# A change to a kernel

A Trainium2 kernel in Tile. Each change is traced through the code before it is run; then its result is given, and at the end why.

## The inputs

From the reference program:

~~~python
D_MODEL = 1024
BATCH = 1
SEQ = 512
DEPTH = 2
CTX_LEN = 256
GRID_W = 64
HEAD_DIM = 64
MIX_DIM = D_MODEL
NORM_EPS = 1e-6
RWKV_HEADS = D_MODEL // 4 // HEAD_DIM
RWKV_DIM = RWKV_HEADS * HEAD_DIM
RWKV_W_LORA = 64
RWKV_A_LORA = 64
RWKV_G_LORA = 128
RWKV_COLS = 3 * RWKV_DIM + 2 * RWKV_W_LORA + 2 * RWKV_A_LORA + RWKV_G_LORA
RWKV_GN_EPS = 64e-5
MLA_HEADS = D_MODEL // 2 // HEAD_DIM
MLA_NOPE = 64
MLA_ROPE = 32
MLA_V = HEAD_DIM
MLA_QK = MLA_NOPE + MLA_ROPE
MLA_Q_RANK = D_MODEL // 2
MLA_KV_RANK = D_MODEL // 4
MLA_DIM = MLA_HEADS * MLA_V
MLA_COLS = MLA_Q_RANK + MLA_KV_RANK + MLA_ROPE
Q_BLOCK = 128
ROPE_BASE = 10000.0
MLSTM_HEADS = D_MODEL // 4 // HEAD_DIM
MLSTM_QK = HEAD_DIM // 2
MLSTM_V = HEAD_DIM
MLSTM_DIM = MLSTM_HEADS * MLSTM_V
MLSTM_CHUNK = 64
GATE_SOFTCAP = 15.0
MLSTM_COLS = 2 * MLSTM_HEADS * MLSTM_QK + 2 * MLSTM_DIM + 4 * MLSTM_HEADS
IN_COLS = RWKV_COLS + MLA_COLS + MLSTM_COLS
FFN_HIDDEN = -(-8 * D_MODEL // (3 * 256)) * 256
~~~

The reference program's inputs, by name, type and shape:

~~~text
x: float32 [1, 512, 1024]
c: float32 [1, 1024]
ctx: float32 [1, 256, 1024]
c_ctx: float32 [1024]
mod_w: float32 [2, 1024, 6144]
mod_b: float32 [2, 6144]
norm1_g: float32 [2, 1024]
norm2_g: float32 [2, 1024]
w_in: float32 [2, 1024, 2736]
w_out: float32 [2, 1024, 1024]
ffn_w_in: float32 [2, 1024, 5632]
ffn_w_out: float32 [2, 2816, 1024]
rwkv_mu: float32 [2, 1152]
rwkv_w0: float32 [2, 2, 256]
rwkv_w2: float32 [2, 2, 64, 256]
rwkv_a0: float32 [2, 2, 256]
rwkv_a2: float32 [2, 2, 64, 256]
rwkv_g2: float32 [2, 128, 256]
rwkv_k_k: float32 [2, 256]
rwkv_k_a: float32 [2, 256]
rwkv_r_k: float32 [2, 4, 64]
rwkv_ln_g: float32 [2, 256]
rwkv_ln_b: float32 [2, 256]
mla_q_norm_g: float32 [2, 512]
mla_w_uq: float32 [2, 512, 768]
mla_kv_norm_g: float32 [2, 256]
mla_w_ukv: float32 [2, 256, 1024]
mla_q_qknorm_g: float32 [2, 96]
mla_k_qknorm_g: float32 [2, 96]
mlstm_conv_w: float32 [2, 3, 256]
mlstm_conv_b: float32 [2, 256]
mlstm_i_b: float32 [2, 2, 4]
mlstm_f_b: float32 [2, 2, 4]
mlstm_norm_g: float32 [2, 256]
~~~

## The kernel

This version passes the check below. Parts that the changes do not touch are left out, as marked.

~~~python
import math
from contextlib import ExitStack
from itertools import chain
import numpy as np
import concourse.bass as bass
import concourse.tile as tile
from concourse import mybir
from concourse._compat import with_exitstack
F32 = mybir.dt.float32
F32R = mybir.dt.float32r
I32 = mybir.dt.int32
AF = mybir.ActivationFunctionType
ALU = mybir.AluOpType
AX = mybir.AxisListType
PSUM = bass.MemoryType.PSUM
LZ = 3
GATES = (13, 13)
REST = ((15, 13, 14, 9, 10, 11, 12, 16, 17, 18, 19, 20, 21, 8), (15, 16, 17, 18, 19, 13, 14, 9, 10, 11, 12, 20, 21, 8),
        (13, 14, 15, 9, 10, 11, 12, 16, 17, 18, 19, 8, 20, 21))
KNOB = ('g0g0', 'a1v0')
AHEAD = 3
QN = 2
EB = 6
POST = (0, 0, 0, 0, 0)
POSTA = (1, 1, 1, 1, 1, 1, 1, 0)
YS = 0
FI = 3
MP = ((0, .4), (-1, 0))
HEN = (1, 0, 0)
PACE = ((-1, 0), (-14.2, 2.9))
DRAM = bass.MemoryType.DRAM
P = 128
D = 1024
KD = D // P
TL, TC = 512, 256
T = TL + TC
NT = T // P
DEPTH = 2
FH = 2816
KF = FH // P
PARTS = (8, 7, 7)
EPS = 1e-6
GN_EPS = 64e-5
CDEC = 0.5 * math.exp(-0.5)
QK_SCALE = 96.0 ** -0.5
MAGIC = float(0x5F3759DF)
N_IN = 22
COLS = {}
# ... lines 49 to 54 left out
N_COL = _n
MOD_PE = [m for k in range(5) for m in (k, KD + k)]
MOD_DVE = [(0, m) for m in range(48) if m not in MOD_PE] + [(1, m) for m in range(48)]
FIRST = (0, 1, 2, 5, 3, 6, 4, 7)
def constants():
    f = np.float32
    c = {}
    i = np.arange(P)
    ident = np.eye(P, dtype=f)
    c["c_id"] = np.stack([ident, ident[::-1]], 1)
    c["c_sel"] = np.concatenate([np.ones((P, 1), f), (i[:, None] // 64 == np.arange(2)).astype(f)], 1)
    s, t = np.arange(64)[:, None], np.arange(64)[None, :]
    masks = np.zeros((2, 2, P, 2, 64), f)
    for d in range(2):
# ... lines 69 to 75 left out
    c["c_maskn"] = np.tile(-0.5 * (s > t), (2, 1)).astype(f)
    lev = [(s // l == t // l) & (s % l < l // 2) & (t % l >= l // 2) for l in (32, 64)]
    c["c_lev"] = np.tile(np.stack(lev, 1), (2, 1, 1)).astype(f)
    c["c_pmk"] = np.stack([(i % 4 == 2 * (i // 32 % 2) + h) for h in range(2)], 1).astype(f)
    c["c_hrow"] = (np.arange(4)[:, None, None] == 2 * np.arange(2)[None, :, None] + i[None, None, :] // 64).astype(f)
    c["c_kb"] = np.stack([np.where(i // 64 == j, -0.5, 1.0) for j in range(2)], 1).astype(f)
    c["c_r64"] = np.tile((np.arange(256) % 64 != 0).astype(f), (P, 1))
    j, q = i[:, None], i[None, :]
    c["c_tri"] = np.stack([(j <= q), (j >= q)], 1).astype(f)
    c["c_qsel"] = (i[:, None] // 32 == np.arange(4)).astype(f)
    inv = np.power(f(10000.0), -np.arange(8, dtype=f) / f(8))
    tok = np.arange(TL)
    ang = np.concatenate([(tok // 64).astype(f)[:, None] * inv, (tok % 64).astype(f)[:, None] * inv], 1)
    cos, sin = np.cos(ang).astype(f), np.sin(ang).astype(f)
    rope = np.concatenate([cos, cos, -sin, sin], 1)
    c["c_rope"] = rope.reshape(4, P, 64).transpose(1, 0, 2).copy()
# ... lines 92 to 96 left out
    def cm(w, width=P):
        *b, K, M = w.shape
        w = w.reshape(*b, K // P, P, M // width, width)
        n = len(b)
        return np.ascontiguousarray(w.transpose(*range(n), n + 2, n + 1, n, n + 3))
    def km(w):
        *b, K, M = w.shape
        n = len(b)
        return np.ascontiguousarray(w.reshape(*b, K // P, P, M).transpose(*range(n), n + 1, n, n + 2))
# ... lines 106 to 117 left out
    def heads(v, axis):
        s = v.shape
        v = v.reshape(*s[:axis], 2, 2, 64, *s[axis + 1:])
        return np.swapaxes(v, axis, axis + 1).reshape(s)
# ... lines 122 to 140 left out
    row = np.concatenate([a["mla_q_qknorm_g"][:, 64:], a["mla_k_qknorm_g"][:, 64:], gb], 1)
# ... lines 142 to 149 left out
def trunk(ctx, tc, I, out, dbg=None):
    nc = tc.nc
    pe, ve, ac, gp, sp = nc.tensor, nc.vector, nc.scalar, nc.gpsimd, nc.sync
    cst = ctx.enter_context(tc.tile_pool(name="cst", bufs=1))
    wp = ctx.enter_context(tc.tile_pool(name="wp", bufs=2))
    hp = ctx.enter_context(tc.tile_pool(name="hp", bufs=8))
    sm = ctx.enter_context(tc.tile_pool(name="sm", bufs=2))
    dr = ctx.enter_context(tc.tile_pool(name="dr", bufs=1, space=DRAM))
    def dump(name, ap):
        if dbg is not None and name in dbg:
            gp.dma_start(out=dbg[name], in_=ap)
    def const(name, pool=None):
        t = (pool or cst).tile(list(I[name].shape), F32, name=name, tag=name, bufs=1)
        sp.dma_start(out=t, in_=I[name])
        return t
    cT = const("cT")
    modb = const("mod_b")
    cols = const("cols")
    idj = const("c_id")
    sel = const("c_sel")
    ident, flip = idj[:, 0], idj[:, 1]
    ones1, hsel = sel[:, 0:1], sel[:, 1:3]
    one128 = cst.tile([P, P], F32, name="one128")
    gp.memset(one128, 1.0)
    def col(l, name, j=0, n=1):
        a = COLS[name][0] + j
        return cols[:, l, a:a + n]
    def rsqrt(dst, src, w, tag):
        t = sm.tile([P, 24], F32, name="nwt" + tag, bufs=1)[:, :w]
        ve.tensor_scalar(dst.bitcast(I32), src.bitcast(I32), -0.5, MAGIC, ALU.mult, ALU.add)
        ve.tensor_tensor(t, dst, dst, ALU.mult)
        ve.tensor_tensor(t, t, src, ALU.mult)
        ve.scalar_tensor_tensor(t, t, -10.0 / 3, t, ALU.add, ALU.mult)
        ve.scalar_tensor_tensor(dst, t, 5.0, dst, ALU.add, ALU.mult)
        ve.tensor_tensor(t, dst, dst, ALU.mult)
        ve.scalar_tensor_tensor(t, t, -0.5 * 9 / 64 * 3 / 8, src, ALU.mult, ALU.mult)
        return ve.scalar_tensor_tensor(dst, t, 1.5 * 3 / 8, dst, ALU.add, ALU.mult)
    def split(hi, lo, src, en=ve):
        ac.activation(hi, src, AF.Copy)
        return en.tensor_tensor(lo, src, hi.bitcast(F32), ALU.subtract)
    def weight(src, k, m, en=ve):
        raw = wp.tile([P, 1024], F32, name="wr", bufs=2)[:, :k * m].rearrange("p (k m) -> p k m", m=m)
        hi = wp.tile([P, 1024], F32R, name="wh", bufs=2)[:, :k * m].rearrange("p (k m) -> p k m", m=m)
        lo = wp.tile([P, 1024], F32R, name="wl", bufs=2)[:, :k * m].rearrange("p (k m) -> p k m", m=m)
        sp.dma_start(out=raw, in_=src)
        split(hi, lo, raw, en)
        return hi, lo
    def pages(n, order=None):
        t = {k: hp.tile([P, 2, T], F32R, name="hpage") for k in order or range(n)}
        return [(t[k][:, 0], t[k][:, 1]) for k in range(n)]
    def mm3(o, a, b, start, stop):
        pe.matmul(o, a[0], b[0], start=start, stop=False)
        pe.matmul(o, a[0], b[1], start=False, stop=False)
        pe.matmul(o, a[1], b[0], start=False, stop=stop)
    KORD = (0, 1, 6, 7, 2, 3, 4, 5)
    def spans(nt):
        return ((0, TL), (TL, nt)) if nt > TL else ((0, nt),)
    def gemm(pool, parts, act, ranges, order=None):
        kl = [(h, lo, j, k0 + j) for h, lo, k0 in parts for j in order or range(h.shape[1])]
        for a, b in ranges:
            ps = pool.tile([P, 512], F32, name="gm")[:, :b - a]
            for i, (h, lo, j, k) in enumerate(kl):
                for n, (x, y) in enumerate(((h, 0), (h, 1), (lo, 0))):
                    pe.matmul(ps, x[:, j], act[k][y][:, a:b], start=(i == 0 and n == 0),
                              stop=(i == len(kl) - 1 and n == 2))
            yield ps, a, b
    def gemm_both(pools, ws, act, order):
        o = [[(f()[:, :b - a], a, b) for f, (a, b) in zip(fs, spans(T))] for fs in pools]
        for i, k in enumerate(order):
            for ps, ((h, lo, _),) in zip(o, ws):
                for n, (x, y) in enumerate(((h, 0), (h, 1), (lo, 0))):
                    for p, a, b in ps:
                        pe.matmul(p, x[:, k], act[k][y][:, a:b], start=(i == 0 and n == 0),
                                  stop=(i == KD - 1 and n == 2))
        return o
    sc = cst.tile([P, KD, 2], F32, name="sc")
# ... lines 226 to 228 left out
    mods = [cst.tile([P, 48, 2], F32, name=f"mod{l}") for l in range(DEPTH)]
    gains = [cst.tile([P, 2, KD, 2], F32, name=f"gain{l}") for l in range(DEPTH)]
    def mod_pe(k, wk, bufs, pool):
        w = wk.tile([P, KD, 2 * P], F32, name="wm", bufs=bufs)
        sp.dma_start(out=w, in_=I["mod_p"][k])
        pt = pool.tile([P, 512], F32, name="mps", bufs=2)
# ... lines 235 to 237 left out
        row = wk.tile([2, 2 * P], F32, name="mrow")
# ... lines 239 to 246 left out
    def silu_rows(wk, pm):
        cb = wk.tile([P, 2, D], F32, name="cB", bufs=1)
        t = wk.tile([P, 2, D], F32, name="cT2", bufs=1)
        for s in range(2):
            for j in range(0, KD, 4):
                ps = pm.tile([P, 512], F32, name="psm")
                for i in range(4):
                    pe.transpose(ps[:, i * P:(i + 1) * P], sc[:, j + i, s:s + 1].to_broadcast([P, P]), ident)
                ac.activation(cb[:, s, j * P:(j + 4) * P], ps, AF.Copy)
        return cb, t
    def mod_dve(l, m, cb, t, wk, bufs):
        w = wk.tile([P, D], F32, name="wd", bufs=bufs)
        md = sp.dma_start(out=w, in_=I["mod_d"][MOD_DVE.index((l, m))])
        for s in ((1, 0) if l == 0 or m < 16 else (0,)):
            ve.tensor_tensor_reduce(out=t[:, s], in0=w, in1=cb[:, s], scale=1.0, scalar=modb[:, l, m:m + 1],
                                    op0=ALU.mult, op1=ALU.add, accum_out=mods[l][:, m, s:s + 1])
        return md
    def gain(l, which, a=0, b=KD):
        n = 1 if l == DEPTH - 1 and which == 1 else 2
        s = mods[l][:, 24 * which + 8 + a:24 * which + 8 + b, :n]
        g = col(l, ("g1", "g2")[which], a, b - a).unsqueeze(2).to_broadcast([P, b - a, n])
        ve.scalar_tensor_tensor(gains[l][:, which, a:b, :n], s, 1.0, g, ALU.add, ALU.mult)
    def norm_stat(acc, X, k, a, b, tmp, en):
        if k == 0:
            ac.activation(acc[:, a:b], X[:, k, a:b], AF.Square)
        else:
            sq = tmp.tile([P, 512], F32, name="sq")[:, :b - a]
            ac.activation(sq, X[:, k, a:b], AF.Square)
            en.tensor_tensor(acc[:, a:b], acc[:, a:b], sq, ALU.add)
    def norm_scale(acc, rng, pm, tag="ss", bufs=1):
        a0 = rng[0][0]
        w = (rng[-1][1] - a0) // P
        ss = pm.tile([P, 512], F32, name=tag, bufs=bufs)
        for n in range(w):
            pe.matmul(ss[:, n:n + 1], acc[:, a0 + n * P:a0 + n * P + P], ones1, start=True, stop=True)
        rs = sm.tile([P, 8], F32, name="rs")[:, :w]
        ms = sm.tile([P, 8], F32, name="ms")[:, :w]
# ... lines 284 to 286 left out
        for a, b in rng:
            bc = pm.tile([P, 512], F32, name="psm")[:, :b - a]
# ... lines 289 to 293 left out
    def norm_page(l, which, X, h, bc, k, a, b, tmp):
        s = int(a >= TL)
        u = tmp.tile([P, 512], F32, name="hu", bufs=3)[:, :b - a]
        ve.tensor_tensor(u, X[:, k, a:b], bc, ALU.mult)
        ac.activation(u, u, AF.Identity, bias=mods[l][:, 24 * which + k, s:s + 1],
                      scale=gains[l][:, which, k, s:s + 1])
        split(h[k][0][:, a:b], h[k][1][:, a:b], u, (ve, gp)[k % 2])
    zs = [dr.tile([N_IN - 8, P, T], F32, name=f"zs{l}") for l in range(DEPTH)]
    ktd = dr.tile([8, 96, T], F32, name="ktd")
    qtd = dr.tile([8, 96, T], F32, name="qtd")
    xs = dr.tile([P, KD, TL], F32, name="xs")
    def in_weight(l, m):
        return [(*weight(I["w_in"][l, m], KD, P), 0)]
    def pads(z):
        for i in (0, 513, 770):
            gp.memset(z[:, i:i + 1], 0.0)
    def shift(t, z, u, c, n):
        e = 769 if n > TL else 512
        ve.tensor_tensor(u[:, :e], z[:, 0:e], z[:, 2:e + 2], ALU.add)
        for a, b in ((0, TL), (TL, n)):
            if b > a:
                o = a + (a > 0)
                i = ve.scalar_tensor_tensor(t[:, a:b], u[:, o:o + b - a], c, t[:, a:b], ALU.mult, ALU.add)
        return i
    ORDER = ((4, 5, 0, 1, 2, 3), (5, 4, 3, 2, 1, 0))
    WK = [(p, j, slice(64 * j, 64 * j + 64), slice(64 - 64 * j, 128 - 64 * j)) for p in range(2) for j in range(2)]
    def joint(a0, a1):
        return bass.AP(tensor=a0.tensor, offset=a0.offset,
                       ap=[list(a0.ap[0]), [a1.offset - a0.offset, 2]] + [list(x) for x in a0.ap[1:]])
    def rwkv_in(l, ctx_out, h, rp, rq, tp, pm, pc, early, each):
        nt = T if ctx_out else TL
        der = rp.tile([P, 24], F32, name="der")
# ... lines 326 to 331 left out
        vt, yt = (rp.tile([P, 2, T], F32, name=n) for n in ("vt", "yt"))
        rr, kx, kk = (rq.tile([P, 2, T], F32, name=n) for n in ("rr", "kx", "kk"))
        wa = [q.tile([P, T], F32, name="wa") for q in (rp, rq)]
        vx = tp.tile([P, 2, T], F32, name="vx", bufs=1)
        dst = [rr[:, 0], rr[:, 1], kx[:, 0], kx[:, 1], vx[:, 0], vx[:, 1], *wa]
        ks, kr = (rp.tile([P, 24], F32, name=n) for n in ("ks", "kr"))
        vt = vt[:, :, :].rearrange("p a (n b) -> p (a n) b", b=256)
        def keys():
            ssk = pm.tile([P, 512], F32, name="psm")[:, :24].rearrange("p (n h) -> p n h", h=4)
            for p in range(2):
                sq = tp.tile([P, T], F32, name="zk")
# ... lines 343 to 347 left out
            krr = tp.tile([P, T], F32, name="zk")[:4]
            for a, b in ((0, 4), (4, 6)):
                pk = pm.tile([P, 512], F32, name="psm")
# ... lines 351 to 353 left out
            for p in range(2):
                for a, b in ((0, 512), (512, T)):
                    bc = pm.tile([P, 512], F32, name="psm")[:, :b - a]
# ... lines 357 to 359 left out
        def values():
            for n in range(NT):
                ps = pm.tile([P, 512], F32, name="psm")
                for p in range(2):
                    pe.transpose(ps[:, p * P:(p + 1) * P], vx[:, p, n * P:(n + 1) * P], ident)
                ac.activation(vt[:, n], ps[:, :256], AF.Copy)
        for m in (2, 3, 4, 5, 6, 7, 0, 1):
            n = nt if m in (0, 1) else T
            z = tp.tile([P, 772], F32, name="zp")
# ... lines 369 to 374 left out
            u = tp.tile([P, 772], F32, name="zu")
# ... lines 376 to 386 left out
        bs = rp.tile([P, NT, 4], F32, name="bs")
        psb = pm.tile([P, 512], F32, name="psm")[:, :24].rearrange("p (n h) -> p n h", h=4)
        for p in range(2):
            rk = tp.tile([P, T], F32, name="zk")
# ... lines 391 to 396 left out
    def rwkv_scan(l, ctx_out, data, wk, rs, pm, pc):
        rr, kx, kk, vt, yt, wa, bs, der = data
        hw = wk.tile([P, 8], F32, name="hw", bufs=1)
        ve.tensor_scalar(hw, cols[:, l, COLS["w0"][0]:COLS["a0"][1]], 0.5, None, ALU.mult)
        lora = wk.tile([P, 2, 256], F32, name="lora", bufs=1)
# ... lines 402 to 404 left out
        S = rs.tile([P, 2, 2, 64], F32, name="st")
        gp.memset(S, 0.0)
        flat = lambda ap: ap.rearrange("p a b -> p (a b)")
        el = lambda: wk.tile([P, 2, 2, P], F32, name="el", bufs=4)
        q64 = lambda n, **k: wk.tile([P, 2, 2, 2, 64], F32, name=n, **k)
        f8 = lambda t: t[:, :, :, :, :].rearrange("p d a c b -> p (d a c) b")
        flat8 = lambda t: t[:, :, :, :, :].rearrange("p d a c b -> p (d a c b)")
        ps512 = lambda: pm.tile([P, 512], F32, name="psm")
        v8 = lambda t: t.rearrange("p (q b) -> p q b", b=64)
        b8 = lambda m: m.unsqueeze(1).to_broadcast([P, 8, 64])
        def prep(nd, has_y):
            tok = [slice(n * P, (n + 1) * P) for n in nd]
            both = lambda t: joint(t[:, :, tok[0]], t[:, :, tok[1]])
            def lowrank(i):
                t = el()
                ps = [ps512()[:, :256].rearrange("p (a t) -> p a t", a=2) for d in range(2)]
                for p in range(2):
                    for d in range(2):
                        hr = slice(64 * d, 64 * d + 64)
                        pe.matmul(ps[d][:, p], lora[hr, i, p * P:(p + 1) * P], wa[i][hr, tok[d]], start=True, stop=True)
                for d in range(2):
                    for p in range(2):
                        c = 4 * i + 2 * d + p
                        ac.activation(t[:, d, p], ps[d][:, p], AF.Tanh, scale=0.5, bias=hw[:, c:c + 1])
                return t
# ... lines 430 to 439 left out
            ex = wk.tile([P, 2, 2, 2, 65], F32, name="ex", bufs=1)
# ... lines 441 to 446 left out
            wl = rs.tile([P, 2, 2, 2], F32, name="wl", bufs=2)
# ... lines 448 to 458 left out
            pr = rs.tile([P, 2, 2, 2, 2, 64], F32, name="pr")
            kb = wk.tile([P, 2, 2, 2, 2, 64], F32, name="kb", bufs=1)
# ... lines 461 to 480 left out
            U = q64("ntr", bufs=1)
            ve.tensor_tensor(f8(U), pnv, b8(maskn), ALU.mult)
            nq = 2 if has_y else 1
            av = wk.tile([P, 2, 2, 2, 2, 64], F32, name="av", bufs=1)
            ar = rs.tile([P, 2, 2, 2, 2, 64], F32, name="ar")
# ... lines 486 to 499 left out
            kt = rs.tile([P, 2, 2, 2, 2, 64], F32, name="kt")
# ... lines 501 to 508 left out
            vu = rs.tile([P, 2, 2, 2, 2, 64], F32, name="vu")
# ... lines 510 to 513 left out
            x1 = rs.tile([P, 2, 2, 2, 64], F32, name="x1", bufs=1)
# ... lines 515 to 521 left out
            tb = lambda: wk.tile([P, 16, 2, 16], F32, name="tb", bufs=1)
# ... lines 523 to 526 left out
            N = wk.tile([P, 16, 16], F32, name="nb", bufs=1)
            X = wk.tile([P, 16, 16], F32, name="xb", bufs=1)
# ... lines 529 to 534 left out
            tm = wk.tile([P, 512], F32, name="iz", bufs=1)
# ... lines 536 to 541 left out
            W = wk.tile([P, 8, 8], F32, name="wb", bufs=1)
# ... lines 543 to 548 left out
            MT, M = q64("imt"), q64("im")
# ... lines 550 to 554 left out
            def each(x, y):
                o = pm.tile([P, 512], F32, name="inv")
                for q, (d, p, c) in enumerate(dpc):
                    a, b = (x, y) if not isinstance(x, tuple) else (x[d], y[d])
                    for j in range(2):
                        hr = slice(64 * j, 64 * j + 64)
                        i = pe.matmul(v8(o)[hr, q], a[hr, d, p, c], b[hr, d, p, c], start=True, stop=True)
                marks.append(i)
                return o
            pz = each(U, M)
            Z = q64("iz", bufs=1)
# ... lines 566 to 571 left out
            Z = q64("iz", bufs=1)
            ve.tensor_tensor(f8(Z), v8(pz), b8(lev[:, 1]), ALU.mult)
            p1 = each((MT2, Z), (Z, MT2))
            mf = rs.tile([P, 2, 2, 2, 64], F32, name="mf", bufs=1)
# ... lines 576 to 579 left out
        def scan(nd, has_y, pr, ar, kt, vu, x1, mf, wl):
# ... lines 581 to 584 left out
            for e in range(2):
                cd = (e, 1 - e)
                pA = pc.tile([P, 2, 2, 2, 64], F32, name="pA")
                pB = pc.tile([P, 2, 2, 2, 64], F32, name="pB")
                for d, p, j, hr in dpj:
                    pe.matmul(pA[hr, 0, d, p], pr[hr, d, p, cd[d], 0], S[hr, d, p], start=True, stop=True)
                xsb = rs.tile([P, 2, 2, 64], F32, name="xsb", bufs=1)
# ... lines 592 to 600 left out
                S2 = rs.tile([P, 2, 2, 64], F32, name="st")
# ... lines 602 to 615 left out
                S = S2
# ... lines 617 to 621 left out
    def rwkv_post(l, ctx_out, data, y, wk, psum):
        rr, kx, kk, vt, yt, wa, bs, der = data
        nn = (T if ctx_out else TL) // P
        g2 = wk.tile([P, 256], F32, name="g2", bufs=1)
        sp.dma_start(out=g2, in_=I["g2"][l])
        n_ = nn * P
        z = wk.tile([P, 772], F32, name="gz", bufs=1)
# ... lines 629 to 636 left out
        u = wk.tile([P, 772], F32, name="gu", bufs=1)
# ... lines 638 to 641 left out
        half = lambda: wk.tile([P, 256], F32, name="ph", bufs=3)
        st = wk.tile([P, 3, NT, 4], F32, name="pst", bufs=1)
# ... lines 644 to 679 left out
    LAT_ONLY = (8, 9, 10, 11, 12, 16, 20, 21)
    def in_rest(l, ctx_out, h, krt, wk, pool, marks):
        for at, m in enumerate(REST[int(KNOB[l][3])]):
            if at == GATES[l]:
                yield
            i = int(PACE[l][0] + PACE[l][1] * at)
            with behind(marks[i:i + 1] if i >= 0 else ()):
                in_tile(l, ctx_out, h, krt, wk, pool, m)
    def in_tile(l, ctx_out, h, krt, wk, pool, m):
        if True:
            n = TL if (not ctx_out and m in LAT_ONLY) else T
            for ps, a, b in gemm(pool, in_weight(l, m), h, spans(n)):
                z = wk.tile([P, 512], F32, name="ze", bufs=2)[:, :b - a]
# ... lines 693 to 696 left out
                pt = pool.tile([P, 512], F32, name="gm")[:, :(b - a) // P * 48].rearrange("p (n c) -> p n c", c=48)
# ... lines 698 to 700 left out
    def page(wk, l, m, n, tag, **kw):
        t = wk.tile([P, 772], F32, name=tag, **kw)[:, :n]
        sp.dma_start(out=t, in_=zs[l][m - 8, :, :n])
        return t
    def latent(l, tiles, gname, n, wk, pool):
        ss = pool.tile([P, 512], F32, name="gm")[:, :8]
# ... lines 707 to 722 left out
        ms = sm.tile([P, 8], F32, name="ms")[:, :nn]
        rs = sm.tile([P, 8], F32, name="r" + gname, bufs=1)[:, :nn]
# ... lines 725 to 727 left out
    def mla_up(l, ctx_out, lat, wk, pm, krt, post, marks):
        steps = iter(POST)
        def fill():
            for _ in range(next(steps, 0)):
                next(post, None)
# ... lines 733 to 735 left out
        rows = wk.tile([P, 64], F32, name="rows", bufs=1)
        sp.dma_start(out=rows, in_=I["rows"][:, l, 0:64])
        units = 0
        def up(act, wt, n, M):
            nonlocal units
            ps = pm.tile([P, 512], F32, name="up")[:, :M]
            i = int(MP[l][0] + units * MP[l][1])
            units += 1
            for k in range(len(act)):
              with behind(marks[i:i + 1] if i >= 0 else ()):
                mm3(ps, [x[:, n * P:(n + 1) * P] for x in act[k]], wt[k], k == 0, k == len(act) - 1)
            return ps
        def up_weight(name, K, a, b):
            wt = []
            for k in range(0, K, 2):
                hi, lo = weight(I[name][l, :, k:k + 2, a:b], 2, b - a)
                wt += [(hi[:, i], lo[:, i]) for i in range(2)]
            return wt
        rt = wk.tile([P, 2, 4, 64], F32, name="rt", bufs=1)
# ... lines 755 to 760 left out
        def rotate(t, i, n0, n1, H):
            m = min(n1, 4) - n0
            if m > 0:
                v, f = t[:, :m], rt[:, i, n0:n0 + m]
                b = wk.tile([P, 4, 4, 32], F32, name="rb", bufs=1)[:, :m, :H]
# ... lines 766 to 775 left out
        def by_channel(src, H, dst, n, h0):
            for a in range(0, H, 4):
                ps = pm.tile([P, 512], F32, name="bc")
                for h in range(4):
                    pe.transpose(ps[:96, h * P:(h + 1) * P], src[:, a + h], ident)
                t = wk.tile([96, 4, P], F32, name="stg", bufs=3)
                ac.activation(t, ps[:96, :512].rearrange("p (h b) -> p h b", b=P), AF.Copy)
                sp.dma_start(out=dst[h0 + a:h0 + a + 4, :, n * P:(n + 1) * P].rearrange("h c t -> c h t"), in_=t)
        def heads(act, r, wt, n0, n1, H, w, extra, dst, h0):
            t = wk.tile([P, 2, 8, 96], F32, name="kn")
            t = t[:, :, :, :].rearrange("p n h c -> p (n h) c")[:, :(n1 - n0) * H]
            t = t.rearrange("p (n h) c -> p n h c", h=H)
            st = wk.tile([P, 2, 24], F32, name="qst")[:, :, :(n1 - n0) * H]
            for n in range(n0, n1):
# ... lines 790 to 792 left out
                sq = wk.tile([P, 512], F32, name="ksq")[:, :H * w].rearrange("p (h b) -> p h b", b=w)
# ... lines 794 to 814 left out
        kr2 = wk.tile([P, NT, 1, 32], F32, name="kr2", bufs=1)
        ks = wk.tile([P, NT], F32, name="ks1", bufs=1)
        sq = wk.tile([P, 512], F32, name="ksq")[:, :NT * 32].rearrange("p (n c) -> p n c", c=32)
# ... lines 818 to 832 left out
        vs = [hp.tile([P, 2, 8, 96], F32, name="hpage") for _ in range(3)]
        for v in vs:
            gp.memset(v[:, :, :, 64:96], 1.0)
        V = [vs[n // 2][:, n % 2] for n in range(NT)]
# ... lines 837 to 841 left out
    def mla_attend(l, ctx_out, y, V, wk, wk2, pm, pv, post):
        nq = T if ctx_out else TL
        psum = lambda: pm.tile([P, 512], F32, name="mx")
        qkg = const("qkg", wk)
        gain = wk.tile([96, 1], F32, name="qkgain", bufs=1)
        ve.tensor_tensor(gain, qkg[:96, l, 0:1], qkg[:96, l, 1:2], ALU.mult)
        idr = wk.tile([P, P], F32R, name="idr", bufs=1)
        ac.activation(idr, ident, AF.Copy)
        def load(h):
            r = []
            for src, i, n in ((ktd, 1, T), (qtd, 0, nq)):
                t = wk.tile([96, T], F32, name="kq", bufs=2)[:, :n]
                dma = sp.dma_start(out=t, in_=src[h, :, :n])
                hi, lo = (w.tile([97, T], F32R, name=f"k{i}{j}", bufs=2)[:, :n] for j, w in enumerate((wk, wk2)))
# ... lines 856 to 865 left out
        def maxima(kq, q0, q1, k0):
            kh, kl, qh, ql = kq
            w = q1 - q0
            mr = wk.tile([P, 4], F32R, name="mr")
            for n in range(q0, q1):
                ps = pm.tile([P, 1024], F32, name="mx", bufs=1)
# ... lines 872 to 877 left out
            pt = pm.tile([P, 512], F32, name="pt")
# ... lines 879 to 882 left out
        def attend(h, kq, q0, q1, k0):
            kh, kl, qh, ql = kq
            w, qs = (q1 - q0) * P, slice(q0 * P, q1 * P)
            po = pv.tile([P, 512], F32, name="po")
            hr = slice(64 * (h % 2), 64 * (h % 2) + 64)
            v0 = 96 * h - 64 * (h % 2)
            kts = range(k0 // P, NT)
            for kt in kts:
                ks = slice(kt * P, (kt + 1) * P)
                ps = pv.tile([P, 512], F32, name="st")[:, :w]
                pe.matmul(ps, kh[0:97, ks], qh[0:97, qs], start=True, stop=False)
                pe.matmul(ps, kh[0:96, ks], ql[0:96, qs], start=False, stop=False)
                pe.matmul(ps, kl[0:96, ks], qh[0:96, qs], start=False, stop=True)
                e = wk2.tile([P, 512], F32, name="pe", bufs=EB)[:, :w]
                ac.activation(e, ps, AF.Exp, scale=QK_SCALE)
# ... lines 898 to 901 left out
            row = wk2.tile([P, 512], F32, name="row")[o:o + 1, :w]
            ac.activation(row, po[o:o + 1, :w], AF.Copy)
            pd = pm.tile([P, 512], F32, name="pt")
            for n in range(q1 - q0):
                pe.transpose(pd[:, n:n + 1], row[:, n * P:(n + 1) * P], one128[o:o + 1, 0:1])
            r = wk.tile([P, 4], F32, name="rden")
            ve.reciprocal(r[:, :q1 - q0], pd[:, :q1 - q0])
            bc = pm.tile([P, 512], F32, name="pt")
# ... lines 910 to 917 left out
        for _ in maxima(kq, *ranges[0]):
# ... lines 919 to 935 left out
        for _ in post:
            pass
        return loads, done
    def gates(l, krt, Q, wk, pool):
        psum = lambda: pool.tile([P, 512], F32, name="gm")
        room = [wk.tile([P, 772], F32, name="lz", bufs=LZ) for _ in range(2)]
        used = [0, 0]
        def small(i, *s):
            n = math.prod(s)
            t = room[i][:, used[i]:used[i] + n]
            used[i] += n
            if len(s) == 1:
                return t
            names = "abcd"[:len(s)]
            return t.rearrange(f"p ({' '.join(names)}) -> p {' '.join(names)}", **dict(zip(names, s)))
        gb = wk.tile([P, 16], F32, name="gb", bufs=1)
        sp.dma_start(out=gb, in_=I["rows"][:, l, 64:80])
        cap = small(0, NT, 16)
        ve.tensor_tensor(cap, krt[:, :, 32:48], gb.unsqueeze(1).to_broadcast([P, NT, 16]), ALU.add)
        ac.activation(cap, cap, AF.Tanh, scale=1.0 / 15)
        c5 = cap.rearrange("p n (d g h) -> p n g d h", d=2, g=2)
        G = small(0, NT, 2, 8)
# ... lines 958 to 964 left out
        pf = psum()[:, :NT * 8].rearrange("p (n g h) -> p n g h", g=2, h=4)
        pe.matmul(pf, flip, G[:, :, :, 4:8], start=True, stop=True)
        st = small(1, 2, NT, 8)
        for g in range(2):
# ... lines 969 to 974 left out
        R = NT * 8
# ... lines 976 to 981 left out
        pr = psum()
        for i, t in enumerate((b, ml)):
            pe.matmul(pr[0:1, R * i:R * i + R], t[:, P - 1:P], ident[0:R, 0:R], start=True, stop=True)
        row = sm.tile([1, 3 * R], F32, name="grow", bufs=1)
        ve.tensor_copy(row[:, 0:2 * R], pr[0:1, 0:2 * R])
        ve.memset(row[:, 2 * R:2 * R + 8], 0.0)
        for k in range(NT - 1):
            o = row[:, 2 * R + 8 * k + 8:2 * R + 8 * k + 16]
            ve.tensor_tensor(o, row[:, 2 * R + 8 * k:2 * R + 8 * k + 8], row[:, 8 * k:8 * k + 8], ALU.add)
            ve.tensor_tensor(o, o, row[:, R + 8 * k:R + 8 * k + 8], ALU.max)
        pe.matmul(pr[:R, 256:257], row[:, 2 * R:3 * R], one128[0:1, 0:1], start=True, stop=True)
        mi = sm.tile([P, 1], F32, name="gmi", bufs=1)[:R]
        ve.tensor_copy(mi, pr[:R, 256:257])
# ... lines 995 to 1000 left out
        pt = psum()
        for i, t in enumerate((g, e, si, we, m)):
            pe.transpose(pt[:, R * i:R * i + R], t, ident[0:R, 0:R])
        ve.tensor_copy(Q, pt[:, :5 * R].rearrange("p (q n h) -> p q n h", q=5, h=8))
        Qc = small(1, 5, NT, 4)
        gp.tensor_copy(Qc, Q[:, :, :, 4:8])
        pf = psum()[:, :120].rearrange("p (q n h) -> p q n h", q=5, h=4)
        pe.matmul(pf, flip, Qc, start=True, stop=True)
        ve.tensor_copy(Q[:, :, :, 4:8], pf)
        ac.activation(Q[:, 2:4], Q[:, 2:4], AF.Exp)
        ac.activation(Q[:, 4], Q[:, 4], AF.Exp, scale=-1.0)
    def conv(l, nt, wk):
        qk = hp.tile([P, 2, T], F32, name="hpage")
        for j in range(2):
            n = nt if j == 0 else T
            z = wk.tile([P, 772], F32, name="lz", bufs=LZ)
# ... lines 1017 to 1032 left out
    def mlstm(l, ctx_out, y, qk, wk, pm, Q, rp):
        nt = T if ctx_out else TL
        ng = wk.tile([P, 2], F32, name="ng", bufs=1)
        ve.tensor_scalar(ng, col(l, "mn", 0, 2), 0.5, None, ALU.mult)
        so = []
        for j in range(2):
            z = page(wk, l, 20 + j, nt, "mo")
            ac.activation(z[:, :nt], z[:, :nt], AF.Tanh, scale=0.5)
            ve.tensor_scalar(z[:, :nt], z[:, :nt], 1.0, ng[:, j:j + 1], ALU.add, ALU.mult)
            so.append(z)
        tri, qsel = const("c_tri", wk), const("c_qsel", wk)
        q, k = qk[:, 0], qk[:, 1]
        kt = wk.tile([P, NT, P], F32, name="mkt", bufs=1)
        va = wk.tile([P, NT, 4, 65], F32, name="mva", bufs=1)
        gp.memset(va[:, :, :, 64:65], 1.0)
        room = wk.tile([P, 2, T], F32, name="mz", bufs=1)
        vz = [room[:, j] for j in range(2)]
        for j in range(2):
            sp.dma_start(out=vz[j], in_=zs[l][10 + j])
        for n in range(NT):
            ps = pm.tile([P, 512], F32, name=("pss", "pbg")[n % 2])
# ... lines 1054 to 1056 left out
            ac.activation(kt[:, n], ps[:, 0:P], AF.Copy)
            ac.activation(va[:, n, :, 0:64], ps[:, P:3 * P].rearrange("p (h b) -> p h b", b=64), AF.Copy)
        room = wk.tile([P, 3, 512], F32, name="mz", bufs=1)
        more, qz = (rp.tile([P, 512], F32, name="ze", bufs=2) for _ in range(2))
        rooms = [room[:, j] for j in range(3)] + [more]
        later = {}
        hs = hp.tile([P, NT, 256], F32, name="hpage")
        seen = set()
        C = []
        for d in range(2):
            c = wk.tile([P, 4, 65], F32, name=f"C{d}", bufs=1)
# ... lines 1068 to 1070 left out
        def chunk(d, i, n):
            has_y = ctx_out or n < 4
            tok = slice(n * P, (n + 1) * P)
            c4 = slice(4 * d, 4 * d + 4)
            pbc = pm.tile([P, 512], F32, name="pbc")
            pb = pbc[:, :P]
            sb = wk.tile([P, 4, 32], F32, name="sb", bufs=1)
            gp.tensor_copy(sb, Q[:, 2, i, c4].unsqueeze(2).to_broadcast([P, 4, 32]))
            pe.transpose(pb, sb[:, :, :].rearrange("p h b -> p (h b)"), ident)
            end = P - 1 if d == 0 else 0
            so = wk.tile([P, 1], F32, name="so")
            ve.tensor_copy(so, pb[:, end:end + 1])
            if has_y:
                qd = wk.tile([P, P], F32, name="qd")
                ve.tensor_tensor(qd, q[:, tok], pb, ALU.mult)
                pbg = pm.tile([P, 512], F32, name="pbg")
                for h in range(4):
# ... lines 1088 to 1091 left out
                else:
                    pss = pm.tile([P, 512], F32, name="pss")
                    gp.tensor_tensor(qz.rearrange("p (h t) -> p h t", t=P), q[:, tok].unsqueeze(1).to_broadcast([P, 4, P]),
                                     qsel[:, :].unsqueeze(2).to_broadcast([P, 4, P]), ALU.mult)
                    pe.matmul(pss, k[:, tok], qz, start=True, stop=True)
                    later[n] = rooms.pop()
                    s = wk.tile([P, 4, P], F32, name="m4", bufs=3)[:, :, :].rearrange("p h t -> p (h t)")
                    for o, e in ((s, d), (later[n], 1 - d)):
                        ve.tensor_tensor(o.rearrange("p (h t) -> p h t", t=P), pss.rearrange("p (h t) -> p h t", t=P),
                                         tri[:, e].unsqueeze(1).to_broadcast([P, 4, P]), ALU.mult)
                s = s.rearrange("p (h t) -> p h t", t=P)
                x = wk.tile([P, 4, P], F32, name="m4", bufs=3)
# ... lines 1104 to 1108 left out
                pn = pm.tile([P, 512], F32, name="pn")[:, :260].rearrange("p (h b) -> p h b", b=65)
                pe.matmul(pn.rearrange("p h b -> p (h b)"), qd, C[d][:, :, :].rearrange("p h b -> p (h b)"),
                          start=True, stop=False)
                for h in range(4):
                    pe.matmul(pn[:, h], x[:, h], va[:, n, h], start=False, stop=(h == 3))
                r = wk.tile([P, 4, 1], F32, name="mr")
                ve.scalar_tensor_tensor(r, pn[:, :, 64:65], -1.0, Q[:, 4, i, c4].unsqueeze(2), ALU.mult, ALU.max)
                ve.tensor_tensor(r, r, pn[:, :, 64:65], ALU.max)
                ve.reciprocal(r, r)
                hv = hs[:, n].rearrange("p (h b) -> p h b", b=64)
                rb = r.to_broadcast([P, 4, 64])
                if n in seen:
                    t = wk.tile([P, 4, 64], F32, name="m1")
                    ve.tensor_tensor(t, pn[:, :, 0:64], rb, ALU.mult)
                    gp.tensor_tensor(hv, hv, t, ALU.add)
                else:
                    seen.add(n)
                    ve.tensor_tensor(hv, pn[:, :, 0:64], rb, ALU.mult)
            if i == NT - 1:
                return
            kd = wk.tile([P, 4, 32], F32, name="kd4", bufs=1)
            gp.tensor_tensor(kd, kt[:, n].rearrange("p (h b) -> p h b", b=32),
                             Q[:, 3, i, c4].unsqueeze(2).to_broadcast([P, 4, 32]), ALU.mult)
            pc = pbc[:, P:P + 260].rearrange("p (h b) -> p h b", b=65)
            mm = pe.matmul(pc.rearrange("p h b -> p (h b)"), kd[:, :, :].rearrange("p h b -> p (h b)"),
                      va[:, n].rearrange("p h b -> p (h b)"), start=True, stop=True)
            cl = wk.tile([P, 4, 65], F32, name="cl", bufs=1)
            ve.tensor_tensor(cl, pc, qsel[:, :].unsqueeze(2).to_broadcast([P, 4, 65]), ALU.mult)
            ve.scalar_tensor_tensor(C[d], C[d], so, cl, ALU.mult, ALU.add)
            marks.append(mm)
        def finish(ns):
            st = wk.tile([P, 2, 8], F32, name="mst")
            for i, n in enumerate(ns):
                sq = wk.tile([P, 256], F32, name="m1")
                ac.activation(sq, hs[:, n], AF.Square)
                ve.tensor_reduce(st[:, 0, 4 * i:4 * i + 4], sq[:, :].rearrange("p (h b) -> p h b", b=64), AX.X, ALU.add)
            ve.tensor_scalar(st[:, 0], st[:, 0], 1.0 / 64, EPS, ALU.mult, ALU.add)
            rsqrt(st[:, 1], st[:, 0], 8, "m")
            for i, n in enumerate(ns):
                hv = hs[:, n].rearrange("p (h b) -> p h b", b=64)
                ve.tensor_tensor(hv, hv, st[:, 1, 4 * i:4 * i + 4].unsqueeze(2).to_broadcast([P, 4, 64]), ALU.mult)
                ps = pm.tile([P, 512], F32, name="pss")
                for j in range(2):
                    pe.transpose(ps[:, j * P:(j + 1) * P], hs[:, n, j * P:(j + 1) * P], ident)
                tok = slice(n * P, (n + 1) * P)
                for j in range(2):
                    ve.tensor_tensor(y[:, 6 + j, tok], ps[:, j * P:(j + 1) * P], so[j][:, tok], ALU.mult)
        for i in range(NT):
            for d in range(2):
# ... lines 1158 to 1162 left out
    def residual(l, which, X, m, ps, a, b):
        s = int(a >= TL)
        return ve.scalar_tensor_tensor(X[:, m, a:b], ps, mods[l][:, 24 * which + 16 + m, s:s + 1], X[:, m, a:b],
                                       ALU.mult, ALU.add)
    def xload(X, l):
        for k in range(KD):
            if l == 0:
                sp.dma_start(out=X[:, k], in_=I["xT"][:, k])
            else:
                sp.dma_start(out=X[:, k, :TL], in_=xs[:, k])
    def pool(name, bufs=2, side="left", space=None):
        kw = {"space": space} if space is not None else {"side": side}
        return tc.tile_pool(name=name, bufs=bufs, reuse_waits="tile", **kw)
    def behind(marks):
        st = ExitStack()
        for i in marks:
            st.enter_context(tc.issue_after(i.ins))
        return st
    early = ExitStack()
    xm = early.enter_context(pool("xm"))
    with pool("x0") as xp, pool("p0", 2, space=PSUM) as pm:
        X = xp.tile([P, KD, T], F32, name="X", bufs=1)
        acc = xp.tile([P, T], F32, name="acc", bufs=1)
# ... lines 1186 to 1192 left out
        for at in range(KD + AHEAD):
            if at < KD:
# ... lines 1195 to 1200 left out
                else:
                    mm = mod_pe(k, xp, 4, pm)
            if at == 1:
                w23 = [in_weight(0, m) for m in (2, 3)]
            if at >= AHEAD:
                k = FIRST[at - AHEAD]
                for bc, a, b in bcs:
                    norm_page(0, 0, X, h, bc, k, a, b, xp)
    kbs = const("c_kb")
    r64 = const("c_r64")
    mask = const("c_mask")
    maskn = const("c_maskn")
    lev = const("c_lev")
    pmk = const("c_pmk")
    marks = (md, mm)
    todo = [(0, m) for m in range(16, 48)] + [(1, m) for m in range(48)]
    def mod_some(n, wk, bufs, ins):
        with tc.issue_after(ins.ins):
            for _ in range(min(n, len(todo))):
                mod_dve(*todo.pop(0), cb, t, wk, bufs)
    for l in range(DEPTH):
        ctx_out = l < DEPTH - 1
        nt = T if ctx_out else TL
        krt = sm.tile([P, NT, 48], F32, name="krt", bufs=1)
        Q = sm.tile([P, 5, NT, 8], F32, name="Q", bufs=1)
        rstack, mstack = ExitStack(), ExitStack()
        rp = rstack.enter_context(pool(f"rp{l}", 1, "right"))
        with pool(f"pm{l}", 2, space=PSUM) as pm, pool(f"pc{l}", 1, space=PSUM) as pc, \
                pool(f"pt{l}", 2, space=PSUM) as pgm, pool(f"rq{l}", 1, "right") as rq:
            both = {}
            if l == 0:
                gm = lambda: pgm.tile([P, 512], F32, name="gm")
                pab = [lambda n=n: pc.tile([P, 2, 2, 2, 64], F32, name=n)[:, :, :, :, :].rearrange(
                    "p a b c d -> p (a b c d)") for n in ("pA", "pB")]
                both = dict(zip((2, 3), gemm_both(((gm, gm), pab), w23, h, FIRST)))
            with pool(f"tp{l}") as tp, behind(marks if l == 0 else ()):
                data = rwkv_in(l, ctx_out, h, rp, rq, tp, pm, pgm, both, lambda i: mod_some(2 if l == 0 else 0, xm, 4, i))
            early.close()
            with pool(f"rs{l}") as rs, pool(f"rg{l}") as wk:
                marks = rwkv_scan(l, ctx_out, data, wk, rs, pm, pc)
                for _ in in_rest(l, ctx_out, h, krt, rp, pgm, marks):
                    gates(l, krt, Q, rs, pgm)
                qk = conv(l, nt, rs)
                lat = [latent(l, (13, 14), "kvn", T, rs, pgm), latent(l, (9, 10, 11, 12), "qn", nt, rs, pgm)]
        y = mstack.enter_context(pool(f"y{l}", 1)).tile([P, KD, T], F32, name="y")
# ... lines 1246 to 1248 left out
        with pool(f"pb{l}", 1, space=PSUM) as psb, pool(f"pu{l}", 2, space=PSUM) as pm, \
                pool(f"mu{l}") as wk:
            marks = mlstm(l, ctx_out, y, qk, wm, psb, Q, rp)
            psum = [lambda: pm.tile([P, 512], F32, name="bc")]
            post = rwkv_post(l, ctx_out, data, y, wp2, psum)
            V = mla_up(l, ctx_out, lat, wk, pm, krt, post, marks)
        lstack.close()
        with pool(f"ma{l}") as wk, pool(f"mb{l}") as wk2, pool(f"pv{l}", 2, space=PSUM) as pv, pool(f"pa{l}", 2, space=PSUM) as pm:
            psum[0] = lambda: pm.tile([P, 512], F32, name="pt")
# ... lines 1258 to 1260 left out
        with ExitStack() as st:
            xp = st.enter_context(pool(f"x{l + 1}", 1, "right"))
            X = xp.tile([P, KD, T], F32, name="X")
# ... lines 1264 to 1276 left out
            def add(which, get, act, order, each, after=None):
                if after is not None:
                    rng = spans(nt) if nt > TL else ((0, 256), (256, 512))
                    acc = tmp.tile([P, T], F32, name="acc", bufs=1)
# ... lines 1281 to 1311 left out
            for part, size in enumerate(PARTS):
                hid = []
                for j in range(k0, k0 + size):
                    wg = [(*weight(I["ffn_in"][l, j, 0], KD, P), 0)]
                    wu = [(*weight(I["ffn_in"][l, j, 1], KD, P), 0)]
                    hh = fp.tile([P, 2, T], F32R, name="hid", bufs=PARTS[0])
                    for (pgt, a, b), (pup, _, _) in zip(gemm(pgm, wg, h, spans(nt)), gemm(pgm, wu, h, spans(nt))):
                        t2 = fp.tile([P, 512], F32, name="ft")[:, :b - a]
# ... lines 1320 to 1325 left out
                def done(m, ins):
                    if l == DEPTH - 1 and part == len(PARTS) - 1:
                        sp.dma_start(out=out[:, m], in_=X[:, m, :TL])
                    elif part < 2:
                        mod_some(1, tmp, 3, ins)
# ... lines 1331 to 1341 left out
def kernel(**inputs):
# ... lines 1343 to 1346 left out
    ins = {n: nc.dram_tensor(f"in_{n}", a.shape, mybir.dt.from_np(a.dtype), kind="ExternalInput").ap()
           for n, a in arrays.items()}
    out = nc.dram_tensor("out_0", (P, KD, TL), F32, kind="ExternalOutput").ap()
# ... lines 1350 to 1355 left out
~~~

## The check

Each version is built for the chip and then run in the instruction-level simulator with its race detector on. The run must end, and the outputs must be finite and agree with the reference within bounds. A version can fail by a data race, a semaphore race, a deadlock, NaN or inf, wrong values, a read of memory that it has not written, or a refusal by the build. The simulator fills memory that was never written with NaN and refuses most reads of bytes that still belong to an earlier tile. Tile gives a tile its slot at its first write; tiles of one tag take their slots in the order in which the code first writes them, while other ready work may be reordered; a deadlock over slots is found when the kernel is built. The race detector takes semaphore waits and drains, with what follows from them, as order. Queue order serves between TensorE's matmuls and transposes, except in the row-tile case below; on another engine it does not order a compute instruction's write after an earlier compute instruction's read, whatever the distance. It also counts as data races, when nothing orders them, two engines on one PSUM bank and 32-partition quadrant, reads included; two matmuls from different row tiles of one tiling mode into one bank and quadrant; and two Pool instructions in which different Q7 cores both read or both write the same 16 partitions, the cores being counted from each operand's start partition. A wait on an engine's compute instruction covers its earlier compute instructions. Most reads of SBUF or PSUM bytes last written under another tensor's name are refused, padding included.

## Change 1, to the kernel above

~~~diff
--- before.py
+++ after.py
@@ -1064,7 +1064,7 @@
         seen = set()
         C = []
         for d in range(2):
-            c = wk.tile([P, 4, 65], F32, name=f"C{d}", bufs=1)
+            c = wk.tile([P, 65], F32, name=f"C{d}", bufs=1)
             gp.memset(c, 0.0)
             C.append(c)
         marks = []
@@ -1107,7 +1107,10 @@
                 ac.activation(x, x, AF.Exp, scale=-1.0)
                 ve.tensor_tensor(x, x, s, ALU.mult)
                 pn = pm.tile([P, 512], F32, name="pn")[:, :260].rearrange("p (h b) -> p h b", b=65)
-                pe.matmul(pn.rearrange("p h b -> p (h b)"), qd, C[d][:, :, :].rearrange("p h b -> p (h b)"),
+                cx = wk.tile([P, 4, 65], F32, name="cl", bufs=2)
+                gp.tensor_tensor(cx, C[d].unsqueeze(1).to_broadcast([P, 4, 65]),
+                                 qsel[:, :].unsqueeze(2).to_broadcast([P, 4, 65]), ALU.mult)
+                pe.matmul(pn.rearrange("p h b -> p (h b)"), qd, cx[:, :, :].rearrange("p h b -> p (h b)"),
                           start=True, stop=False)
                 for h in range(4):
                     pe.matmul(pn[:, h], x[:, h], va[:, n, h], start=False, stop=(h == 3))
@@ -1129,12 +1132,11 @@
             kd = wk.tile([P, 4, 32], F32, name="kd4", bufs=1)
             gp.tensor_tensor(kd, kt[:, n].rearrange("p (h b) -> p h b", b=32),
                              Q[:, 3, i, c4].unsqueeze(2).to_broadcast([P, 4, 32]), ALU.mult)
-            pc = pbc[:, P:P + 260].rearrange("p (h b) -> p h b", b=65)
-            mm = pe.matmul(pc.rearrange("p h b -> p (h b)"), kd[:, :, :].rearrange("p h b -> p (h b)"),
-                      va[:, n].rearrange("p h b -> p (h b)"), start=True, stop=True)
-            cl = wk.tile([P, 4, 65], F32, name="cl", bufs=1)
-            ve.tensor_tensor(cl, pc, qsel[:, :].unsqueeze(2).to_broadcast([P, 4, 65]), ALU.mult)
-            ve.scalar_tensor_tensor(C[d], C[d], so, cl, ALU.mult, ALU.add)
+            pc = pbc[:, P:P + 65]
+            for h in range(4):
+                hr = slice(32 * h, 32 * h + 32)
+                mm = pe.matmul(pc[hr], kd[:, h], va[:, n, h], start=True, stop=True)
+            ve.scalar_tensor_tensor(C[d], C[d], so, pc, ALU.mult, ALU.add)
             marks.append(mm)
         def finish(ns):
             st = wk.tile([P, 2, 8], F32, name="mst")
~~~

### Trace

1. The diff, hunk by hunk.
- Hunk 1: the state tiles `C0`, `C1` shrink from [P, 4, 65] to [P, 65] fp32, bufs=1, still zeroed by `gp.memset(c, 0.0)`.
- Hunk 2: new tile `cx` [P, 4, 65], tag "cl", bufs=2, written on GpSimd from `C[d]` and `qsel`, both broadcast. It replaces `C[d]` as the moving operand of the first matmul into `pn`.
- Hunk 3: `pc` becomes `pbc[:, 128:193]`. One matmul becomes four, h = 0..3, each into `pc[32h:32h+32]` with lhsT `kd[:, h]` and rhs `va[:, n, h]`. The old `cl` tile and its masking are removed, and the update of `C[d]` reads `pc` straight from PSUM. `marks` receives the last of the four matmuls.

2. Hunk 1, writers and readers of `C`. The diff context shows `gp.memset(c, 0.0)` over the whole new tile before any chunk, so all 128 × 260 B are written under the names `C0`, `C1`. The printed readers are the new `gp.tensor_tensor` and the `scalar_tensor_tensor`, both adapted to two dims. Lines of `mlstm` and `chunk` are partly left out; the diff context covers the gap at 1068 to 1070 and the end of the gap at 1104 to 1108, neither with an old-shape use of `C`.

3. Do the values agree? Old form: `pc[m, h, b]` = sum over tokens t of `kd[t, m]·va[t, n, h, b]`, with m = 32h' + c. `c_qsel` is `i // 32 == arange(4)`, so `cl[m, h, b]` keeps only h = m // 32. The old `C[m, h, :]` is therefore zero off h = m // 32, since it starts at 0 and is scaled by the finite per-partition `so`. New form: `pc[32h + c, b]` = sum over t of `kd[t, h, c]·va[t, n, h, b]`, which is exactly the old kept block. With `C_new[m] = so[m]·C_new[m] + pc[m]`, induction gives `C_new[m, :] = C_old[m, m // 32, :]`. Then `cx[m, h, b] = C_new[m, b]·qsel[m, h]` rebuilds the old tile. For m = 70: qsel row (0, 0, 1, 0), block h = 2 kept, written by the matmul into partitions 64..95. The operand of the `pn` matmul is unchanged in value.

4. Legality of the GpSimd instruction. `cx`, `C[d]` and `qsel` are all SBUF, fp32, starting at partition 0 over 128 partitions. Dim 0 is the partition; the broadcasts are zero steps in later dims, which stay inside each row (65 elements of `C`, 4 of `qsel`). No PSUM operand is present, which GpSimd could not reach.

5. Pool neighbours. Before the new instruction on Pool: the memsets of `C` and `va`, the `sb` copy, the `qz` product (reads `qsel`); after it: `hv` add and the `kd` product. The detector counts two Pool instructions, when nothing orders them, in which different cores both read or both write the same 16 partitions. Every one of these operands starts at partition 0, so core k serves partitions 16k..16k+15 in each. For the shared read of `qsel` and the memset-then-read of `C`, the same core meets the same partitions. No pair differs.

6. Cross-engine order on `C[d]`. Trip (d, i): Pool reads `C[d]` for `cx`, then VectorE rewrites `C[d]` in place at the end of the chunk; trip (d, i+1) reads it on Pool again. These are write-after-read and read-after-write on one tile in traced order, which Tile records and turns into semaphore waits. The read for `cx` precedes the update in the code, so it takes the state before chunk i, as the old matmul did. On the last trip, i = 5, `return` comes before the update and the read is still made when `has_y`.

7. Tag "cl". The old `cl` allocation is gone, so the only printed user has bufs=2. Each `cx` is written once and read by one matmul in the same chunk. Slots: chunk (0,0) slot A, (1,0) slot B, (0,1) waits for the matmul of (0,0) to release A. That matmul needs `qd` and the `pn` bank, released by the previous chunk's VectorE reads, none of which depend on a later `cx`. For l = 1, chunks with n ≥ 4 allocate none. No cycle forms. Space per partition: before 2×1040 + 1040 = 3120 B; after 2×260 + 2×1040 = 2600 B, a decrease.

8. Legality of the four matmuls. lhsT `kd[:, h]` is [128, 32], rhs `va[:, n, h]` is [128, 65], output [32, 65] fp32 at PSUM partitions 0, 32, 64, 96, bytes 512..771 of the `pbc` bank. K = 128 from partition 0, so all four use one row tile and four column tiles. Is the output at partition 96 allowed? The Trainium skill, TensorE: Matmul & The Clock Gate, states that the tile position must match the operands' start partitions at 0/32/64/96, with the output's start partition as the column tile, and reports a measured 4×4 packing. The same page carries a remark that quadrant 3 of the older bus-select table is not supported; it places that field on the matmul for trn1, and the 16-tile measurement uses the fourth column group. By the stated rule, h = 3 is legal. The odd width of 65 fp32 columns keeps 4-byte alignment.

9. PSUM bits and collisions. The Trainium skill, PSUM — Partial Sum Buffer, says `first_mm` clears bits, not data, over the bank × quadrants written, and that different column tiles may write one bank at once while different row tiles may not. Matmul h clears quadrant h and overwrites its own 65 columns; nothing accumulates. `pb` at columns 0..127 keeps its data. The earlier transpose into `pb` also reads from partition 0 with K = 128, so no row tile differs, and TensorE queue order serves. VectorE reads of `pb` (`so`, `qd`) share the bank with the new writes; they lie in the same tile `pbc`, whose same-bank pairs of two engines Tile serialises. The `pn` group (start at the `cx` matmul, four accumulating writes) is in another tile and bank and is untouched.

10. The new read of `pc`. `ve.scalar_tensor_tensor(C[d], C[d], so, pc, ...)` reads 128 partitions × 65 columns; the four matmuls write 0..31, 32..63, 64..95, 96..127 under the name `pbc`, leaving none unwritten. It has one PSUM tensor input, which is the limit. `C[d]` and the pointer scalar `so` both start at SBUF partition 0. The next chunk's `pbc` (bufs=1 in `psb`) waits for this read through the tile's release.

11. Removed block and marks. The removed `cl` product carried the wait on the matmul; the update now depends on all four writers directly. `marks` gains one entry per chunk except on the last trip, i = 5, as before, so the indices in `mla_up` stay the same.

12. Weighing. Values are identical by step 3, coverage is complete, tags cannot cycle, space falls. The riskiest new access is the matmul into `pc[96:128]` for h = 3, closed by `hr = slice(32 * h, 32 * h + 32)` landing on the permitted start of 96 with both inputs at partition 0; a refusal by the build there is the residual risk. The version is expected to pass.

Verdict before the run: it passes the check (chance of passing: 73 in 100).

### Result

The version passed the check. It also gave the right result on a Trainium2 chip.

## Why change 1 passed

A near version failed with a data race:

~~~text
PsumBankConflict: PSUM bank conflict (core 0): PE WRITE(pn_4533) and the earlier PE WRITE(pn_4533) both use PSUM bank 3, partitions 0-31, and nothing orders them: the earlier instruction is PE instruction #2505 and engine PE is only synchronized with PE instructions through #2498. PSUM collision: two Tensor Engine matmuls from different row tiles (stationary operands at SBUF partitions 0 and 32, tiling mode 32x128) write the same PSUM bank quadrant (partitions 0-127 and 0-127) without ordering. The PE array runs different row tiles of one tiling mode concurrently; on trn2 this is NRT error 1004 (PSUM_COLLISION) at 4 or more fp32 columns per matmul and silently wrong sums at 1-2 columns.
[cut]
~~~

From that version to this one (the hunks that bear on the fault; 5 others are left out):

~~~diff
--- before.py
+++ after.py
@@ -1107,6 +1108,9 @@
                 ve.tensor_tensor(x, x, s, ALU.mult)
                 pn = pm.tile([P, 512], F32, name="pn")[:, :260].rearrange("p (h b) -> p h b", b=65)
-                for h, hr in enumerate(HR):
-                    pe.matmul(pn[:, h], qd[hr], C[d][hr], start=(h == 0), stop=False)
+                cx = wk.tile([P, 4, 65], F32, name="cl", bufs=2)
+                gp.tensor_tensor(cx, C[d].unsqueeze(1).to_broadcast([P, 4, 65]),
+                                 qsel[:, :].unsqueeze(2).to_broadcast([P, 4, 65]), ALU.mult)
+                pe.matmul(pn.rearrange("p h b -> p (h b)"), qd, cx[:, :, :].rearrange("p h b -> p (h b)"),
+                          start=True, stop=False)
                 for h in range(4):
                     pe.matmul(pn[:, h], x[:, h], va[:, n, h], start=False, stop=(h == 3))
~~~

The change could most easily have broken where the compact `C[d]` [P, 65] meets TensorE per head. The near version fed it directly: `pe.matmul(pn[:, h], qd[hr], C[d][hr], ...)`. Its stationary `qd[hr]` starts at SBUF partitions 0, 32, 64, 96 with K = 32, and every output covers all 128 partitions of the one `pn` bank. The message names two `pn_4533` writes with stationary operands at partitions 0 and 32, mode 32x128, bank 3: likely h = 0 and h = 1 of that loop.

The rule is in the message and in the Trainium skill, PSUM — Partial Sum Buffer: different row tiles may not write one bank and quadrant at once, while different column tiles may share a bank. The two agree.

The line that keeps this version right is the `gp.tensor_tensor` building `cx` from `C[d]` and `qsel`: the head selection moves into a mask, and one matmul with the whole `qd` (K = 128, partition 0) writes `pn`. The four `pc[hr]` matmuls split only the output: `kd[:, h]` starts at partition 0 for every h, so they are column tiles of one row tile, on partitions 0..31, 32..63, 64..95, 96..127. The chip run gave the right result with them.

The trace in hindsight. Steps 8 and 9 decided it: `kd[:, h]` has K = 128 from partition 0, so the `pc[hr]` matmuls are column tiles in disjoint quadrants. The trace did not single out `cx` as the guard against row tiles in `pn`; step 9 passed that group as "untouched", although its first matmul has a new moving operand, with `qd` still whole. Step 2 rested partly on left-out lines of `chunk`, and step 9 on the builder serialising accesses to `pbc`; the pool `psb` with one buffer, on which step 10 rests, is printed, as is its passing to `mlstm`. The build and the chip run settle the doubt about the output at partition 96.

To carry over. When one matmul is split per head into a shared PSUM bank, check which side is sliced: slicing the output partitions gives column tiles that may share the bank, while slicing the operands' SBUF start partitions gives row tiles that collide on the same bank and quadrant unless ordered.
